# A change to a kernel

A Trainium2 kernel in raw Bass. Each change is traced through the code before it is run; then its result is given, and at the end why.

## The inputs

From the reference program:

~~~python
D_MODEL = 1024
BATCH = 1
SEQ = 512
DEPTH = 1
N_META = 16
D_MIX = 2 * D_MODEL
D_SSD = D_MIX // 2
SSD_HEAD_DIM = 64
SSD_HEADS = D_SSD // SSD_HEAD_DIM
SSD_GROUPS = 2
SSD_HEADS_PER_GROUP = SSD_HEADS // SSD_GROUPS
SSD_STATE = 128
SSD_CONV = 4
SSD_CHUNK = 256
D_XBC = D_SSD + 2 * SSD_GROUPS * SSD_STATE
D_S5 = D_MIX - D_SSD
S5_GROUP_WIDTH = 16
S5_GROUPS = D_S5 // S5_GROUP_WIDTH
S5_STATE = 64
D_FF = 4 * D_MODEL
D_IN_PROJ = D_SSD + D_XBC + SSD_HEADS + D_S5
NORM_EPS = 1e-5
DT_MIN = 0.001
DT_MAX = 0.1
_first_inputs = first_inputs
_narrow_inputs = first_inputs
DEPTH_2 = 2
CTX_LEN = 256
GRID_W = 64
CONV_DIM = 512
CONV_K = 31
NA_HEADS = 8
HEAD_DIM = 64
NA_DIM = NA_HEADS * HEAD_DIM
NA_KH_MAX = 8
NA_KW = 16
ROPE_THETA = 10000.0
FFN_DIM = 2816
FFN_CONV_K = 3
N_BRANCH = 2
EPS = 1e-6
GLU_END = 2 * CONV_DIM
QKV_END = GLU_END + 3 * NA_DIM
IN_DIM = QKV_END + N_BRANCH * D_MODEL
_drawn_inputs = setup_inputs
def setup_inputs(seed=0):
    out = dict(first_inputs(seed))
    for name, value in second_inputs(seed + 1).items():
        if name != "x":
            out[name + "_2"] = value
    return out
def setup_inputs(seed=0):
    import zlib
    import numpy as np
    out = dict(_drawn_inputs(seed))
    spreads = {}
    factors = {'lam_re': 6.675,
     'ctx_2': 2.748,
     'norm1_g_2': 8.0,
     'conv_dw_b_2': 8.0,
     'conv_ln_g_2': 8.0,
     'conv_ln_b_2': 8.0,
     'na_rpb_2': 8.0,
     'norm2_g_2': 6.392,
     'ffn_dw_b_2': 6.896,
     'final_norm_g_2': 2.837}
    for name, (base, spread) in spreads.items():
        noise = np.random.default_rng([zlib.crc32(name.encode()), seed]).standard_normal(out[name].shape)
        drawn = base * np.exp(spread * noise) if base else spread * noise
        out[name] = jnp.asarray(drawn.astype(out[name].dtype))
    for name, factor in factors.items():
        out[name] = (out[name] * factor).astype(out[name].dtype)
    return out
~~~

## The kernel

This version passes the check below. Parts that the changes do not touch are left out, as marked.

~~~python
import itertools
import math
import numpy as np
import concourse.bass as bass
import concourse.mybir as mybir
from concourse.alu_op_type import AluOpType as ALU
F32 = mybir.dt.float32
F32R = mybir.dt.float32r
ACT = mybir.ActivationFunctionType
AX = mybir.AxisListType
P = 128
DM = 1024
NT = DM // P
SEQ, N_META = 512, 16
# ... lines 15 to 22 left out
LB = 8
# ... lines 24 to 29 left out
CTX = 256
CONV, KTAP = 512, 31
PADT = KTAP // 2
# ... lines 33 to 37 left out
GW, GH = 64, 8
# ... lines 39 to 41 left out
R = 4
CREDIT = 4
U_U, U_DT, U_XBC, U_Z = 0, 8, 9, 21
# ... lines 45 to 53 stand in the diff
N_UNITS = N_B1 + N_WHOLE + 2 * N_LAYER + 8
WHOLE = (N_B1, N_B1 + N_WHOLE)
WIN_AT = [0, 1, 3, 4]
# ... lines 57 to 59 left out
    at = 0
# ... lines 61 to 72 left out
class Steps:
    def __init__(self, sem, names, first=0):
        self.sem, self.names, self.n = sem, names, len(names)
        self.first, self.taken = first, 0
    def part(self, passes):
# ... lines 78 to 80 left out
    def credit(self, eng):
        eng.nop().then_inc(self.sem, CREDIT * self.n)
    def past(self, step, i=0, back=0):
        return (i + (self.first + CREDIT - back)) * self.n + self.names.index(step) + 1
def build(nc, A, out, ud, yd, pd):
    base, K = 16640, 1024
    def at(name, shape, offset, dt=F32):
        assert base + offset + int(np.prod(shape[1:])) * 4 <= 229368, name
        return nc.alloc_sbuf_tensor_at(name, shape, dt, offset=base + offset, align_bytes=4)
# ... lines 90 to 95 left out
    every_steps = []
# ... lines 97 to 110 left out
    O_HL = O_HH + 16 * K
# ... lines 112 to 114 left out
    O_C = O_HL + 16 * K
# ... lines 116 to 118 left out
    O_M = O_V + NVEC * 4
    mod = at("mod", [P, 2, 48, 2], O_M)
    cs = at("cs", [P, 8, 2], O_M + 768)
    gm = at("gm", [P, 2, 2, 8, 2], O_M + 832)
    O_KC = -(-(base + O_M + 832 + 256) // 64) * 64 - base
# ... lines 124 to 129 stand in the diff
    ones512 = cst[:, CONST["ones512"]:CONST["ones512"] + P]
    tri = cst[:, CONST["tri"]:CONST["tri"] + P]
    rot = cst[:, CONST["rot"]:CONST["rot"] + P]
# ... lines 133 to 142 left out
    unit_done = [sem(f"unit_done{s}") for s in range(R)]
    acc_free = [sem(f"acc_free{s}") for s in range(R)]
# ... lines 145 to 164 left out
    def ada_worked(eng, u):
        s, rnd = ada_slot(u)
        if u < ADA_RAW:
            eng.wait_ge(lo_done[s], rnd + 1)
        else:
            eng.wait_ge(ada_used, u - ADA_RAW + 1)
# ... lines 171 to 182 left out
    def split_hi(act, g, i=0, rb=0):
        if g >= N_UNITS or whole(g):
            return
        s, rnd = slot(g, i, rb)
        act.wait_ge(landed[s], (raw_round(g, i, rb) + 1) * 16)
        act.wait_ge(unit_done[s], rnd + 1)
        act.activation(whi[:, s], wraw[:, s], ACT.Copy).then_inc(hi_done[s], 1)
# ... lines 190 to 233 left out
        for kt in range(nk):
# ... lines 235 to 239 left out
        for kt in range(nk):
# ... lines 241 to 244 left out
    def pe_quad(pe, g, i, rb, xh, xl, T, nk=8, hi=None, lo=None, wide=False, c0=0, more=None, between=None, held=None, early=None):
        tail = nk - 2
        def product(j, w, x, kt, start=False, stop=False):
# ... lines 248 to 253 left out
        if whole(g):
# ... lines 255 to 264 left out
            for j in range(R):
# ... lines 266 to 269 left out
                last.then_inc(unit_done[slot(g + j, i, rb)[0]], 1)
# ... lines 271 to 274 left out
        for kt in range(tail):
# ... lines 276 to 302 left out
        for j in range(R):
# ... lines 304 to 312 left out
            if slot(g + j)[0] != held:
                last.then_inc(unit_done[slot(g + j, i, rb)[0]], 1)
    def read_out(g, i=0, rb=0, back=0):
        return slot(g, i, rb)[1] + 2 - back
# ... lines 317 to 323 stand in the diff
    ntt = at("ntt", [P, 2, TM], NS + 16 * TM)
    nst = at("nst", [P, 2, 5], NS + 24 * TM)
    n_sq, n_acc, n_sum, n_root, n_rec, n_row, n_t, n_hi, n_lo, n_fin = (
        steps("norm_square", "sq"), steps("norm_squares_added", "acc"), steps("norm_sum", "sum"),
# ... lines 328 to 334 left out
    def norm_square(act, n, kt, src, T, ready):
        ready(act, kt)
        if kt >= 2 or n:
            act.wait_ge(n_acc.sem, n_acc.past("acc", squares(n) + kt - 2))
        act.activation(nsq[:, kt % 2, 0:T], src(kt), ACT.Square).then_inc(n_sq.sem, 1)
    def norm_add(dve, n, kt, T):
        a = nacc[:, 0:T]
        dve.wait_ge(n_sq.sem, n_sq.past("sq", squares(n) + kt))
        if kt == 0:
            if n:
                dve.wait_ge(n_sum.sem, n_sum.past("sum", n - 1))
            dve.tensor_copy(a, nsq[:, 0, 0:T]).then_inc(n_acc.sem, 1)
        else:
            dve.drain()
            dve.tensor_tensor(a, a, nsq[:, kt % 2, 0:T], ALU.add).then_inc(n_acc.sem, 1)
    def norm_act(act, n, T, eps, split=True, shift=None, dst=None, sums=6, one=False, between=None):
# ... lines 351 to 353 left out
        if T > 512:
            act.wait_ge(n_row.sem, n_row.past("row", n))
            act.activation(flat(nrs[:, 0:T], T), ps[:, 6:8, 0:HALF], ACT.Copy).then_inc(n_root.sem, 1)
# ... lines 357 to 361 left out
    def norm_root_act(act, n, T, eps, sums=6):
        act.wait_ge(n_sum.sem, n_sum.past("sum", n))
# ... lines 364 to 373 left out
    def norm_hi_act(act, n, kt, T, shift=None, dst=None, one=False):
# ... lines 375 to 377 left out
    def raw_hi_act(act, n, kt, src, g, dst):
        act.activation(dst[:, kt, 0:SEQ], src(kt), ACT.Copy, scale=g(kt)).then_inc(n_hi.sem, 1)
# ... lines 380 to 387 left out
    def keep_busy(pe, bank, n):
        for _ in range(n):
            pe.matmul(ps[:, bank, 0:2 * P], ident, cst[:, 0:2 * P], start=True, stop=True)
# ... lines 391 to 393 left out
    def norm_last_sums_pe(pe, n, T):
        pe.wait_ge(n_acc.sem, n_acc.past("acc", squares(n) + NT - 2))
# ... lines 396 to 401 left out
    def norm_sums_pe(pe, n, T, bank=6):
# ... lines 403 to 436 left out
        for kt in range(NT):
# ... lines 438 to 447 left out
        for kt in range(NT):
# ... lines 449 to 503 left out
    def proj_act(act):
        for m in range(NT):
            s, rnd = slot(U_U + m)
            act.wait_ge(unit_done[s], rnd + 2)
            if m >= 2:
                act.wait_ge(s_uw[m % 2], 16 * (m // 2))
            act.activation(uk[:, m % 2].rearrange("p k (a c) -> p a c k", a=2),
                           ps[:, 2 * s:2 * s + 2, 0:HALF].rearrange("p a (c k) -> p a c k", k=LB), ACT.Copy).then_inc(acc_free[s], 1)
# ... lines 512 to 515 left out
        act.wait_ge(unit_done[s], rnd + 2)
# ... lines 517 to 527 left out
        for m in range(XBC_TILES):
            s, rnd = slot(U_XBC + m)
            act.wait_ge(unit_done[s], rnd + 2)
# ... lines 531 to 538 left out
        def z_body(i):
            for j in range(4):
                s, rnd = slot(U_Z + j, i, 1)
                act.wait_ge(unit_done[s], rnd + 2)
# ... lines 543 to 573 left out
        for c in range(PHASES_DVE):
            s5_phases(dve, c)
    s_cs = sem("silu_c")
# ... lines 577 to 619 stand in the diff
        dve.drain()
        for l in range(2):
            for k, off in ((0, 8), (1, 32)):
                g = colr(f"n{k + 1}{l}", 8).unsqueeze(2).to_broadcast([P, 8, 2])
                dve.tensor_scalar(gm[:, l, k], mod[:, l, off:off + 8], 1.0, None, ALU.add)
# ... lines 625 to 628 left out
    XS = O_HC + 16 * K
# ... lines 630 to 702 left out
    def ssd_sums_pe(pe, c):
        pe.wait_ge(d_sq.sem, d_sq.past("sq", c - 1))
        for kt in range(NT):
            last = pe.matmul(ps[:, 4, c - 1:c], xbc[:, kt, chunk(c)], ones[:, 0:1], start=kt == 0, stop=kt == NT - 1)
        if c == NCH - 1:
            last.then_inc(n_sum.sem, 1)
    def ssd_pe(pe):
# ... lines 710 to 716 stand in the diff
            if c > 2:
                ada_turn(pe, c - 3)
            if c > 1:
                ssd_y_pe(pe, c - 1, 0)
                if c > 2:
                    pe.wait_ge(f_r.sem, f_r.past("ada", c - 3))
                ada(0, 2)
            ssd_rows_pe(pe, c, 2)
            if c > 1:
# ... lines 726 to 739 stand in the diff
        for g in range(2):
            ssd_y_pe(pe, NCH - 1, g)
# ... lines 742 to 752 left out
    def ssd_keep_act(act, c):
# ... lines 754 to 756 left out
        act.activation(btok[:, :], ps[:, 2, 0:256].rearrange("p (a b) -> p a b", a=2), ACT.Copy).then_inc(d_bt.sem, 1)
# ... lines 758 to 788 left out
        for kt in range(NT):
# ... lines 790 to 823 left out
        last = dve.tensor_tensor(xdt[:, :], ps[:, 0:2].rearrange("p a (h d) -> p (a h) d", d=HEAD),
                                 adt[:, c, 1].unsqueeze(2).to_broadcast([P, 16, HEAD]), ALU.mult)
# ... lines 826 to 882 left out
        for kt in range(NT):
# ... lines 884 to 911 left out
        dve.wait_ge(n_sum.sem, n_sum.past("sum", n))
# ... lines 913 to 933 left out
    ba = at("ba", [P, 2, 4, LB, 16], Z1 + 21888)
    bat = at("bat", [P, 2, 4, P], Z1 + 25984)
# ... lines 936 to 947 left out
    ka = [at("ka0", [16, 8, LB, 16], Z2 + 15296), at("ka1", [16, 8, LB, 16], O_HL + 12 * K)]
    dd = at("dd", [16, 2, 8, 16], O_KC + 6208)
# ... lines 950 to 969 left out
    e_pa, e_pv = steps("s5_param_scalar", "step", "mag", "sin"), steps("s5_param_vector", "ls", "angle", "kept")
    f_tab, f_v, f_l = steps("s5_tables", "tab"), steps("s5_scan", "rot", "sp"), steps("s5_lo", "lo")
    f_hd, f_w, f_y = steps("s5_head", "bat", "k"), steps("s5_states", "w"), steps("s5_output", "y")
    f_a, f_g, f_h = steps("s5_head_copied", "bat", "kac"), steps("s5_gelu", "g"), steps("s5_hi", "hi")
# ... lines 974 to 1071 left out
        ins = eng.tensor_copy(ej[:, :, pr, LB * LB], e2[:, :, LB, pr])
# ... lines 1073 to 1076 left out
    def s5_load(sp, i):
        if i >= 3:
            sp.wait_ge(f_y.sem, f_y.past("y", i - 3))
        for k in range(LB):
            sp.dma_start(u3[i % 3][16 * k:16 * k + 16], ud[i].rearrange("(g h) (k c) -> k h g c", g=8, k=LB)[k]).then_inc(s_u3[i % 3], 16)
# ... lines 1082 to 1156 left out
    def s5_bat_pe(pe, i):
        pe.wait_ge(f_tab.sem, f_tab.past("tab", i))
        pe.wait_ge(f_r.sem, f_r.past("ada", max([a for k, a in ADA_END.items() if k <= i - 3], default=2)))
        for r in range(2):
# ... lines 1161 to 1178 stand in the diff
        pe.wait_ge(f_a.sem, f_a.past("bat", i))
        pe.wait_ge(f_v.sem, f_v.past("rot", i, 1))
        pe.wait_ge(s_u3[i % 3], 128 * (i // 3 + 1))
        for p in range(4):
            for r in range(2):
                for g in range(2):
                    last = pe.matmul(ps[64 * g:64 * g + 64, 4 + r, p * NBW:(p + 1) * NBW],
                                     bat[:, r, p, 64 * g:64 * g + 64], u3[i % 3][:, 2 * p + g, 0:NBW], start=True, stop=True)
        last.then_inc(f_w.sem, 1)
    def s5_y_pe(pe, i, between):
        n = NBW - 1
        pe.wait_ge(f_v.sem, f_v.past("sp", i))
        pe.wait_ge(f_g.sem, f_g.past("g", i, 1))
        for p in range(4):
            for r in range(2):
                for half in range(2):
                    for g in range(2):
                        h = slice(64 * g, 64 * g + 64)
                        pe.matmul(ps[64 * half:64 * half + 64, 6 + g, p * n:(p + 1) * n],
                                  cab[h, i % 2, r, p, 1 + 4 * half:5 + 4 * half].rearrange("p k h -> p (k h)"), spv[h, r, p],
                                  start=p == 0 and r == 0, stop=False)
        between()
        pe.wait_ge(f_d[i % 2], 128 * (i // 2 + 1))
        for p in range(4):
            for g in range(2):
                for half in range(2):
                    last = pe.matmul(ps[64 * half:64 * half + 64, 6 + g, p * n:(p + 1) * n],
                                     mt[:, i % 2, 2 * p + g, 64 * half:64 * half + 64], u3[i % 3][:, 2 * p + g, NB0:], start=False, stop=p == 3)
        last.then_inc(f_y.sem, 1)
    def s5_pe(pe):
        pe.wait_ge(s_m0, 1)
        s5_w_pe(pe, 0)
        g = U_GLU - 2
        pe.wait_ge(acc_free[g % R], read_out(g))
        ada_pe(pe, ADA_SSD, ADA_SSD + ADA_HEAD)
        all_freed(pe, U_GLU)
# ... lines 1215 to 1240 stand in the diff
        b = head_bank(i)
        act.wait_ge(f_hd.sem, f_hd.past("bat", i))
        for r in range(2):
            act.activation(dec[:, i % 2, r, :, 1:], s5m8[:, 4 * i:4 * i + 4].unsqueeze(2).to_broadcast([P, 4, NBW - 1]), ACT.Copy)
        act.activation(bat[:, :], ps[:, b:b + 2].rearrange("p r (q m) -> p r q m", q=4), ACT.Copy).then_inc(f_a.sem, 1)
    def s5_kernel_act(act, i):
        b = head_bank(i)
# ... lines 1248 to 1255 stand in the diff
            act.dma_start(mt[16 * k:16 * k + 16, i % 2, :, 16 * k:],
                          ka[i % 2][:, :, 0:LB - k].rearrange("p g k h -> p g (k h)")).then_inc(f_d[i % 2], 16)
    def s5_hi(act, i):
        act.wait_ge(s_yr[i], 16)
        act.activation(hhi[:, i], yf[:, i % 2], ACT.Copy).then_inc(f_h.sem, 1)
    def s5_y_out(eng, i):
        eng.wait_ge(f_g.sem, f_g.past("g", i))
        if i >= 2:
            eng.wait_ge(s_yr[i - 2], 16)
        for k in range(LB):
            eng.dma_start(yd[i % 2].rearrange("(g h) (k c) -> k h g c", g=8, k=LB)[k], yk[16 * k:16 * k + 16, i % 2]).then_inc(s_yw[y_way(i)], 16)
    def s5_act(act):
        act.wait_ge(s_m0, 1)
        for i in range(2):
            s5_bat_act(act, i)
# ... lines 1271 to 1287 stand in the diff
                s5_move(act, i + 2)
            elif i == NT - 1:
# ... lines 1290 to 1303 stand in the diff
        n = NORM["s5"]
        out_done = lambda e, kt: e.wait_ge(acc_free[(U_GLU + 2 * kt) % R], read_out(U_GLU + 2 * kt))
        src = lambda kt: s5o[:, kt]
        for m in range(NT):
            g = U_GLU + 2 * m
            split_hi(act, g + R)
            s, rnd = slot(g + 1)
            act.wait_ge(unit_done[s], rnd + 2)
            act.wait_ge(acc_free[g % R], read_out(g, 0, 0, 1))
            act.activation(sgl[:, m % 2], ps[:, s, :], ACT.Sigmoid, bias=col("b_glu", m + 8)).then_inc(acc_free[s], 1)
# ... lines 1314 to 1322 left out
    def glu_dve(dve):
        n, src = NORM["s5"], lambda kt: s5o[:, kt]
        for m in range(NT):
            g = U_GLU + 2 * m
            s, rnd = slot(g)
            dve.wait_ge(unit_done[s], rnd + 2)
# ... lines 1329 to 1339 left out
    def out2_act(act):
# ... lines 1341 to 1347 left out
        act.wait_ge(unit_done[s], rnd + 2)
        for kt in range(NT):
# ... lines 1350 to 1361 left out
        for kt in range(NT):
# ... lines 1363 to 1365 left out
    def raw_pe(pe, U, n, xh, xl, sums, late=None):
        pe_quad(pe, U, 0, 0, xh, xl, SEQ, early=sums, between=lambda: norm_rows_pe(pe, NORM[n], SEQ), **normed(n))
# ... lines 1368 to 1372 left out
        s5_bat_pe(pe, 0)
        s5_k_pe(pe, 0)
# ... lines 1375 to 1384 stand in the diff
            pe_quad(pe, U_FF + 16 * b, c, 4, xah, xal, SEQ, early=None if b else lambda: norm_sums_pe(pe, n, SEQ),
                    between=None if b else lambda: norm_rows_pe(pe, n, SEQ), **normed("mlp"))
            for j in range(4):
                pe_unit(pe, U_FF + 16 * b + 4 + j, c, 4, xah, xal, SEQ)
            if last:
                norm_sums_pe(pe, NORM["c0a"], CTX)
            pe_quad(pe, U_FF + 16 * b + 8, c, 4, hhi, hlo, SEQ, hi=lambda pe, kt: pe.wait_ge(m_h.sem, m_h.past("hi", c * 8 + (8 * b + kt))),
                    lo=lambda pe, kt: pe.wait_ge(m_l.sem, m_l.past("lo", c * 8 + (8 * b + kt))))
            if last:
                norm_rows_pe(pe, NORM["c0a"], CTX)
# ... lines 1395 to 1399 left out
    def mlp_act(act, context):
        act.dma_start(resc[:, :], A["ctxT"]).then_inc(s_c, 16)
        first = NORM["c0a"]
        def chunk(c):
            for m in range(8):
                act.wait_ge(acc_free[(U_FF + m) % R], read_out(U_FF + m, c, 4))
                act.wait_ge(m_l.sem, m_l.past("lo", c * 8 + m, 2))
                act.activation(rv[:, m % 2], rl[:, m % 2], ACT.Square).then_inc(m_v.sem, 1)
                split_hi(act, U_FF + m + R, c, 4)
                act.wait_ge(m_v.sem, m_v.past("v", c * 8 + m))
                act.activation(hhi[:, m], rv[:, m % 2], ACT.Copy).then_inc(m_h.sem, 1)
                for kt in (2 * m, 2 * m + 1) if c is LAST and m < 4 else ():
                    norm_square(act, first, kt, context.src, CTX, lambda e, kt: e.wait_ge(s_c, 16))
# ... lines 1413 to 1420 left out
        for kt in range(NT):
# ... lines 1422 to 1426 left out
    def mlp_dve(dve, context):
        first = NORM["c0a"]
        r = raw_row_dve(dve, NORM["mlp"])
        def scaled(c, m):
            s, rnd = slot(U_FF + m, c, 4)
            dve.wait_ge(unit_done[s], rnd + 2)
            dve.wait_ge(m_v.sem, m_v.past("v", c * 8 + m, 2))
            dve.scalar_tensor_tensor(rl[:, m % 2], ps[:, s, :], 0.0, r, ALU.max, ALU.mult).then_inc(acc_free[s], 1)
        def chunk(c):
            scaled(c, 0)
            for m in range(8):
# ... lines 1438 to 1440 left out
                dve.tensor_tensor(hlo[:, m], rv[:, m % 2], hhi[:, m].bitcast(F32), ALU.subtract).then_inc(m_l.sem, 1)
# ... lines 1442 to 1451 left out
        norm_rec_dve(dve, first, CTX)
        for m in range(R):
            add_unit_dve(dve, N_B1 - 8 + m, 0, 0, m, res, SEQ)
        norm_scale_dve(dve, first, context.src, CTX, context.gain(0), context.modv(0), one=True)
        for m in range(R, NT):
            add_unit_dve(dve, N_B1 - 8 + m, 0, 0, m, res, SEQ)
            norm_add(dve, NORM["final1"], m - R, SEQ)
# ... lines 1459 to 1496 stand in the diff
    shared = {}
    U_KV = N_B1 + N_WHOLE + N_LAYER
    class Pass:
        def __init__(self, key, layer, lat, U):
            self.key, self.l, self.lat, self.U = key, layer, lat, U
            self.T = SEQ if lat else CTX
# ... lines 1503 to 1561 left out
    def kv_act(act, p, then):
        n = then.norm(0)
        for kt in range(NT):
            norm_square(act, n, kt, then.src, then.T, SUMS[then.key + "a"])
        for j in range(4):
            s, rnd = slot(p.U + j)
            act.wait_ge(unit_done[s], rnd + 2)
# ... lines 1569 to 1582 left out
        for kt in range(NT):
# ... lines 1584 to 1616 left out
        for kt in range(NT):
# ... lines 1618 to 1620 left out
        for kt in range(NT):
# ... lines 1622 to 1642 left out
    def scores_pe(pe, p, n):
        hp, j = divmod(n, p.nj)
        qT, kT, vT = heads[hp]
# ... lines 1646 to 1648 left out
        for part in range(2 if p.lat else 1):
# ... lines 1650 to 1667 left out
    def values_pe(pe, p, n):
        hp, j = divmod(n, p.nj)
        qT, kT, vT = heads[hp]
# ... lines 1671 to 1834 left out
    def post_dve(dve, p, i):
        h, k = divmod(i, 3) if p.lat else (i, 2)
        qT, kT, vT = heads[h]
# ... lines 1838 to 1994 left out
        def product(g, w, x, kt, start=False, stop=False):
# ... lines 1996 to 2035 left out
        for kt in range(2):
# ... lines 2037 to 2119 left out
    def ffn_pe(pe, p, q):
        for U, D, t0, n in ffn_units(p):
            up = U if t0 else U + R
            more = (xchi, xclo) if q else None
# ... lines 2124 to 2147 left out
        for kt in range(nk):
# ... lines 2149 to 2155 left out
        pe_quad(pe, D, 0, 0, h2hi, h2lo, T, nk, more=(hi, lo), **ready)
# ... lines 2157 to 2173 left out
        for kt in range(NT):
# ... lines 2175 to 2177 left out
        for kt in range(NT):
# ... lines 2179 to 2192 left out
        for kt in range(NT):
# ... lines 2194 to 2197 left out
        norm_scale_dve(dve, n, c1.src, CTX, c1.gain(0), c1.modv(0), (xkhi, xklo), also=lambda kt: add(1) if kt == 2 else add(2) if kt == 5 else None)
# ... lines 2199 to 2217 left out
        for kt in range(NT):
# ... lines 2219 to 2222 left out
        for kt in range(NT):
# ... lines 2224 to 2231 left out
        for kt in range(NT):
# ... lines 2233 to 2277 left out
    def ffn_dve(dve, p, q):
# ... lines 2279 to 2281 left out
        for U, D, t0, n in ffn_units(p):
            def gate(m):
# ... lines 2284 to 2287 left out
                dve.tensor_tensor(gated[:, j, 0:W], f[:, j, 1] if q else fs[:, j, 0, 0:T], f[:, j, 0, 0:W], ALU.mult).then_inc(p.f_v.sem, 1)
                dve.wait_ge(p.f_h.sem, p.f_h.past("hi", t0 + m))
                dve.tensor_tensor(hl[:, m, 0:W], gated[:, j, 0:W], h[:, m, 0:W].bitcast(F32), ALU.subtract).then_inc(p.f_v.sem, 1)
            for m in range(n):
                t, j = t0 + m, m % 2
                for k, name in enumerate("ag"):
                    s = slot(U + 2 * m + k)[0]
                    dve.wait_ge(p.f_a.sem, p.f_a.past(name, t))
# ... lines 2296 to 2324 left out
        for kt in range(NT):
# ... lines 2326 to 2335 left out
    def norm_all(eng, p, k):
# ... lines 2337 to 2339 left out
        def act_part(act):
# ... lines 2341 to 2343 left out
            norm_act(act, n, p.T, "eps6", True, shift, dst=(xkhi, xklo) if p.key == "c1" else None, sums=None if name == "l1b" else 6)
        def dve_part(dve):
            if name in SUMS:
                for kt in range(NT):
# ... lines 2348 to 2361 stand in the diff
            sp.dma_start(pm[:, 0:3], A["s5_lam"]).then_inc(s_5in, 16)
            for h in range(4):
                sp.dma_start(xin[:, 2 * h:2 * h + 2], A["x0T"][:, 2 * h:2 * h + 2]).then_inc(s_in[h], 16)
            def load(g, row, i=0, rb=0):
                s = g % R
                if whole(g - R):
                    sp.wait_ge(unit_done[s], slot(g, i, rb)[1] + 1)
                elif g >= R:
                    sp.wait_ge(lo_done[s], freed_round(g, i, rb))
                sp.dma_start(wraw[:, s], A["stream"][row]).then_inc(landed[s], 16)
# ... lines 2372 to 2377 left out
            sp.dma_start(bin5[:, :], A["s5_bc"][:, 0:2]).then_inc(s_5b, 16)
            sp.dma_start(cst[:, 256:], A["consts"][:, 256:]).then_inc(s_more, 16)
            segment(R, R, U_OUT1 - R)
            sp.wait_ge(e_pv.sem, e_pv.past("kept"))
            sp.wait_ge(e_pa.sem, e_pa.past("mag"))
            sp.dma_start(pd, kept[:, :]).then_inc(s_kept, 16)
            segment(U_OUT1, U_OUT1, R)
            def unit_worked(sp, g):
                s, rnd = slot(g)
                sp.wait_ge(unit_done[s], rnd + 2)
            def load_ada(u):
                s, rnd = ada_slot(u)
                if u < ADA_RAW:
                    sp.wait_ge(lo_done[s], rnd)
                    sp.dma_start(wraw[:, s], A["w_ada"][u]).then_inc(landed[s], 16)
                    return
                if rnd:
                    sp.wait_ge(ada_used, u - ADA_RAW - RA + 1)
                else:
                    unit_worked(sp, U_OUT1 + R + (s - U_OUT1) % R)
                sp.dma_start(wada[:, s], A["w_ada"][u]).then_inc(ada_landed[s], 16)
# ... lines 2399 to 2401 left out
            sp.wait_ge(s_kept, 16)
            sp.wait_ge(n_lo.sem, n_lo.past("lo", 2 * NT - 1))
            sp.wait_ge(d_sq.sem, d_sq.past("sq", NCH - 2))
            sp.dma_start(ks[:, :], pd).then_inc(s_back, 16)
            sp.dma_start(cc5[:, :], A["s5_bc"][:, 2:4]).then_inc(s_5c, 16)
            sp.wait_ge(n_sum.sem, n_sum.past("sum", NORM["ssd"]))
            sp.dma_start(d5[:, :], A["s5_d"]).then_inc(s_5c, 16)
            for b in range(2):
                sp.wait_ge(s_uw[b], 16 * (NT // 2))
            for i in range(2):
                s5_load(sp, i)
# ... lines 2413 to 2424 stand in the diff
            s5_y_back(sp, NT - 1)
            segment(U_GLU + R, U_GLU + R, N_B1 - U_GLU - R)
# ... lines 2427 to 2433 left out
            for kt in range(0, NT, 2):
                sp.wait_ge(n_fin.sem, n_fin.past("fin", NT + kt + 1))
                sp.dma_start(out[:, kt:kt + 2], res[:, kt:kt + 2]).then_inc(s_out, 16)
            sp.wait_ge(s_out, 16 * (NT // 2))
        @block.tensor
        def _(pe):
            pe.wait_ge(s_cst, 32)
            keep_busy(pe, 5, 6)
            norm_sums_pe(pe, NORM["mix"], TM)
            keep_busy(pe, 5, 4)
            norm_rows_pe(pe, NORM["mix"], TM)
            keep_busy(pe, 5, 4)
            proj_pe(pe)
            ssd_pe(pe)
            keep_busy(pe, 5, 4)
            raw_pe(pe, U_OUT1, "ssd", hhi, hlo, lambda: raw_sums_ssd(pe), lambda: s5_first_pe(pe))
            s5_pe(pe)
            add_pe(pe, U_GLU, 4, hhi, hlo, SEQ, hi=lambda pe, kt: glu_hi_pe(pe, kt),
                   lo=lambda pe, kt: pe.wait_ge(f_l.sem, f_l.past("lo", kt)))
            raw_pe(pe, U_OUT2, "s5", xah, xal, lambda: norm_sums_pe(pe, NORM["s5"], SEQ))
            keep_busy(pe, 5, 4)
            mlp_pe(pe)
            for p in passes:
                if p.key == "c1":
                    kv_pe(pe, p, passes[3])
                    continue
                mix_pe(pe, p)
                merge_pe(pe, p)
                if p.one:
                    pe_quad(pe, p.U + 44, 0, 0, m1, mlo, p.T, hi=lambda pe, kt: pe.wait_ge(p.m_w.sem, p.m_w.past("w", kt)))
                    norm_rows_pe(pe, passes[1].norm(0), SEQ)
                    for j in range(R):
                        pe_unit(pe, p.U + 48 + j, 0, 0, m1, mlo, p.T)
                elif p.l == 0:
                    out_latent_pe(pe, p, passes[0])
                    ffn_pe(pe, p, passes[0])
                else:
                    add_pe(pe, p.U + 44, 2, mhi, mlo, p.T, hi=lambda pe, kt: pe.wait_ge(p.m_h.sem, p.m_h.past("hi", kt)),
                           lo=lambda pe, kt: pe.wait_ge(p.m_l.sem, p.m_l.past("lo", kt)))
                    keep_busy(pe, 5, 6)
                    norm_last_sums_pe(pe, p.norm(1), p.T)
                    norm_rows_pe(pe, p.norm(1), p.T)
                    keep_busy(pe, 6, 2)
                    ffn_pe(pe, p, None)
            keep_busy(pe, 5, 3)
            norm_last_sums_pe(pe, NORM["final2"], SEQ)
            norm_rows_pe(pe, NORM["final2"], SEQ)
        @block.scalar
        def _(act):
            act.dma_start(cst[:, 0:256], A["consts"][:, 0:256]).then_inc(s_cst, 16)
            act.dma_start(vec[:, :], A["vecs"]).then_inc(s_cst, 16)
            s5_exp_act(act)
            for kt in range(NT):
                norm_square(act, NORM["mix"], kt, lambda kt: xin[:, kt], TM, lambda e, kt: e.wait_ge(s_in[kt // 2], 16))
            act.wait_ge(s_cst, 32)
            root_ahead(act)
            for g in range(2):
                split_hi(act, g)
            norm_act(act, NORM["mix"], TM, "eps5", between=lambda: [split_hi(act, g) for g in (2, 3)])
            s5_sin_act(act)
            act.activation(cs[:, :], colr("c", 16).rearrange("p (k c) -> p k c", c=2), ACT.Silu).then_inc(s_cs, 1)
            proj_act(act)
            ssd_act(act)
            act.dma_start(res[:, :], A["x0T"][:, :, N_META:]).then_inc(s_x, 16)
            norm_root_act(act, NORM["ssd"], SEQ, "eps5", 4)
            act_units(act, U_OUT1, 1)
            s5_act(act)
            glu_act(act)
            out2_act(act)
            mlp_act(act, passes[0])
            for p in passes:
                if p.key == "c1":
                    kv_act(act, p, passes[3])
                    continue
                mix_act(act, p)
                merge_act(act, p, passes[1])
                if p.one:
                    out_context_act(act, p, passes[1])
                elif p.l == 0:
                    out_latent_act(act, p, passes[0])
                    ffn_act(act, p, passes[0])
                else:
                    add_norm_act(act, p.U + 44, p.norm(1), p.src, p.T)
                    norm_all("act", p, 1)(act)
                    ffn_act(act, p, None)
            norm_act(act, NORM["final2"], SEQ, "eps6", split=False, sums=None)
        @block.vector
        def _(dve):
            s5_param_dve(dve)
            for kt in range(NT):
                norm_add(dve, NORM["mix"], kt, TM)
            dve.wait_ge(s_cst, 32)
            norm_dve(dve, NORM["mix"], lambda kt: xin[:, kt], TM, g1("g_mix"))
            proj_dve(dve)
            ssd_dve(dve)
            dve.wait_ge(s_x, 16)
            s5_begin_dve(dve)
            norm_rec_dve(dve, NORM["ssd"], SEQ)
            r = raw_row_dve(dve, NORM["ssd"])
            for m in range(R):
                add_unit_dve(dve, U_OUT1 + m, 0, 0, m, res, SEQ, r=r)
            dve.wait_ge(s_back, 16)
            dve.wait_ge(s_5c, 32)
            s5_tables(dve, 0)
            for m in range(R, NT - 1):
                add_unit_dve(dve, U_OUT1 + m, 0, 0, m, res, SEQ, r=r)
            dve.drain()
            s5_tables(dve, 1)
            add_unit_dve(dve, U_OUT1 + NT - 1, 0, 0, NT - 1, res, SEQ, r=r)
            dve.drain()
            s5_dve(dve)
            ada_dve(dve)
            glu_dve(dve)
            out2_dve(dve)
            mlp_dve(dve, passes[0])
            for p in passes:
                if p.key == "c1":
                    kv_dve(dve, p, passes[3])
                    continue
                mix_dve(dve, p)
                merge_dve(dve, p, passes[1])
                if p.one:
                    out_context_dve(dve, p, passes[1])
                elif p.l == 0:
                    out_latent_dve(dve, p, passes[0])
                    ffn_dve(dve, p, passes[0])
                else:
                    add_norm_dve(dve, p.U + 44, p.norm(1), p.res, p.T, gate=p.modv(2))
                    norm_all("dve", p, 1)(dve)
                    ffn_dve(dve, p, None)
# ... lines 2564 to 2569 stand in the diff
            split_lo(pool, U_DT + R)
            pool_units(pool, U_XBC, 5)
            ssd_pool(pool)
            pool_units(pool, U_OUT1, 1)
            for i in range(NT - 1):
                s5_y_out(pool, i)
                s5_y_back(pool, i)
            for g in range(U_GLU, U_GLU + R):
                split_lo(pool, g)
            pool_units(pool, U_GLU, (N_B1 - U_GLU) // R - 1)
            for p in passes:
                if p.key == "c1":
                    pool_units(pool, p.U, 2)
                else:
                    mix_pool(pool, p)
                    if p.one:
                        for j in range(R):
                            split_lo(pool, WHOLE[1] + j)
                    else:
                        pool_units(pool, p.U + 36, 20 if p is passes[-1] else 21)
# ... lines 2590 to 2611 left out
    return c
def tiles(w):
    k, m = w.shape
    return w.reshape(k // P, P, m // P, P).transpose(2, 1, 0, 3)
def rows_of_512(w):
    n, k, m = w.shape
    w = w.reshape(n, k // P, P, m // 1536, 3, 512).transpose(0, 3, 1, 4, 2, 5)
    return w.reshape(-1, 2, P, 512).transpose(0, 2, 1, 3).reshape(-1, P, 8, P)
def unit_stream(a):
    units = []
    def add(w):
        w = w.reshape(P, -1)
        if w.shape[1] < 8 * P:
# ... lines 2625 to 2629 left out
    for part in (w[:, o_dt + 16:], dt, w[:, DM:o_dt], w[:, :DM]):
        for u in tiles(part):
# ... lines 2632 to 2703 left out
def window_bias(rpb):
# ... lines 2705 to 2708 left out
    rows = np.arange(GH)
# ... lines 2710 to 2748 left out
~~~

## The check

Each version is built for the chip and then run in the instruction-level simulator with its race detector on. The run must end, and the outputs must be finite and agree with the reference within bounds. A version can fail by a data race, a semaphore race, a deadlock, NaN or inf, wrong values, a read of memory that it has not written, or a refusal by the build. The simulator fills memory that was never written with NaN and refuses most reads of bytes that still belong to an earlier tile.

## Change 1, to the kernel above

~~~diff
--- before.py
+++ after.py
@@ -45,9 +45,12 @@
 U_OUT1, U_GLU, U_OUT2, U_FF = 29, 37, 53, 61
 N_B1 = U_FF + 4 * 16
 N_ADA = 2 * 48
-ADA_SSD = 36
+ADA_SSD = 48
 ADA_HEAD = 4
 ADA_RAW = ADA_SSD + ADA_HEAD
+ADA_S5 = [8, 8, 8, 8, 8, 4, 0]
+ADA_AT = [ADA_RAW + sum(ADA_S5[:i]) for i in range(8)]
+assert ADA_AT[7] == N_ADA
 RA = 8
 N_LAYER = 20 + 24 + 8 + 16 + 8 + 16 + 8 + 12 + 8
 N_WHOLE = 52
@@ -124,6 +127,7 @@
     kctx = at("kctx", [P, 4, CTX], O_KC)
     vctx = at("vctx", [P, 2, CONV], O_KC + 4 * K)
     SC = O_KC + 8 * K
+    SA = SC + (-SC) % 512
     ps = nc.alloc_psum_tensor("ps", [P, 8, 512], F32)
     ident = cst[:, CONST["ident"]:CONST["ident"] + P]
     ones = cst[:, CONST["ones"]:CONST["ones"] + P]
@@ -317,7 +321,7 @@
     def all_freed(eng, U):
         for s in range(R):
             eng.wait_ge(acc_free[s], (U - 1 - s) // R + 2 if U > s else 1)
-    NS = SC + 32 * K
+    NS = SA + 32 * K
     nsq = at("nsq", [P, 2, TM], NS)
     nacc = at("nacc", [P, TM], NS + 8 * TM)
     nrs = at("nrs", [P, TM], NS + 12 * TM)
@@ -577,43 +581,43 @@
     ar = at("ar", [P, 512], O_C + 4 * CONST["keep"])
     s_ar = sem("ada_rows_zeroed")
     f_c, f_r = steps("ada_turned", "cols"), steps("ada_scalar", "rows", "ada")
-    def ada_bank(a):
-        return 3 if a < ADA_SSD // 12 else 2 + a % 2
     def ada_pe(pe, first, last):
         for u in range(first, last):
-            a, j = divmod(u, 12)
+            j = u % 16
             s, rnd = ada_slot(u)
+            if j == 0 and u > ADA_SSD:
+                pe.wait_ge(f_r.sem, f_r.past("rows", u // 16 - 1))
             pe.wait_ge((landed if u < ADA_RAW else ada_landed)[s], (rnd + 1) * 16)
             w = (wraw if u < ADA_RAW else wada)[:, s].rearrange("p (k a) m -> p k (a m)", k=2)
             for h in range(2):
-                kt, part = divmod(2 * j + h, 3)
-                ins = pe.matmul(ps[32 * part + 32:32 * part + 34, ada_bank(a), :], cs[:, kt], w[:, h], start=kt == 0, stop=kt == 7)
+                kt, part = divmod(2 * j + h, 4)
+                ins = pe.matmul(ps[32 * part:32 * part + 2, 3, :], cs[:, kt], w[:, h], start=kt == 0, stop=kt == 7)
             ins.then_inc(lo_done[s] if u < ADA_RAW else ada_used, 1)
     def ada_rows(act, a):
-        for part in range(3):
-            ada_worked(act, 12 * a + 9 + part)
+        for u in range(16 * a + 12, 16 * a + 16):
+            ada_worked(act, u)
         act.wait_ge(f_c.sem, f_c.past("cols", a, 1))
-        for part in range(3):
-            h = slice(32 * part + 32, 32 * part + 34)
-            ins = act.activation(ar[h], ps[h, ada_bank(a), :], ACT.Copy)
+        for part in range(4):
+            h = slice(32 * part, 32 * part + 2)
+            ins = act.activation(ar[h], ps[h, 3, :], ACT.Copy)
         ins.then_inc(f_r.sem, 1)
     def turned_bank(a):
-        return 3 if a < ADA_SSD // 12 else 0
+        return 3 if a < ADA_SSD // 16 else 0
     def ada_cols(act, a):
         act.wait_ge(f_c.sem, f_c.past("cols", a))
-        cols = ps[:, turned_bank(a), 0:24].rearrange("p (j a c) -> p a j c", j=4, a=3)
-        act.activation(mod[:, :].rearrange("p l m c -> p (l m c)")[:, 24 * a:24 * a + 24].rearrange("p (a j c) -> p a j c", a=3, j=4),
+        cols = ps[:, turned_bank(a), 0:32].rearrange("p (j a c) -> p a j c", j=4, a=4)
+        act.activation(mod[:, :].rearrange("p l m c -> p (l m c)")[:, 32 * a:32 * a + 32].rearrange("p (a j c) -> p a j c", a=4, j=4),
                        cols, ACT.Copy).then_inc(f_r.sem, 1)
     def ada_turn(pe, a):
         pe.wait_ge(f_r.sem, f_r.past("rows", a))
         pe.wait_ge(f_r.sem, f_r.past("ada", a, 1))
-        pick = ident[:, 32:].rearrange("p (a b) -> p a b", a=3)[:, :, 0:2]
+        pick = ident.rearrange("p (a b) -> p a b", a=4)[:, :, 0:2]
         for j in range(4):
-            ins = pe.matmul(ps[:, turned_bank(a), 6 * j:6 * j + 6], ar[:, j * P:(j + 1) * P], pick, start=True, stop=True)
+            ins = pe.matmul(ps[:, turned_bank(a), 8 * j:8 * j + 8], ar[:, j * P:(j + 1) * P], pick, start=True, stop=True)
         ins.then_inc(f_c.sem, 1)
-    ADA_END = {1: 3, 3: 4, 4: 5, 6: 6, 7: 7}
+    ADA_END = {1: 3, 3: 4, 5: 5}
     def ada_dve(dve):
-        dve.wait_ge(f_r.sem, f_r.past("ada", NT - 1))
+        dve.wait_ge(f_r.sem, f_r.past("ada", N_ADA // 16 - 1))
         for l in range(2):
             b = colr(f"bada{l}", 48).unsqueeze(2).to_broadcast([P, 48, 2])
             dve.tensor_tensor(mod[:, l], mod[:, l], b, ALU.add)
@@ -710,7 +714,7 @@
         ssd_prologue_pe(pe)
         ssd_turn_pe(pe, 0)
         for c in range(1, NCH):
-            a = 12 * (c - 2)
+            a = 16 * (c - 2)
             ada = lambda b, e: ada_pe(pe, a + b, a + e) if c > 1 else None
             ssd_rows_pe(pe, c, 0)
             ssd_rows_pe(pe, c, 1)
@@ -726,14 +730,14 @@
                 ada(2, 4)
                 ssd_y_pe(pe, c - 1, 1)
             ssd_rows_pe(pe, c, 3)
-            ada(4, 6)
+            ada(4, 8)
             if c == 1:
                 ssd_state_pe(pe, 0)
             ssd_turn_pe(pe, c)
-            ada(6, 9)
+            ada(8, 12)
             if c < NCH - 1:
                 ssd_state_pe(pe, c)
-            ada(9, 12)
+            ada(12, 16)
             if c == 1:
                 pe.wait_ge(d_exps.sem, d_exps.past("exps"))
                 pe.wait_ge(s_ar, 1)
@@ -1161,18 +1165,22 @@
             for p in range(4):
                 last = pe.transpose(ps[:, head_bank(i) + r, p * P:(p + 1) * P], ba[:, r, p].rearrange("p k h -> p (k h)"), ident)
         last.then_inc(f_hd.sem, 1)
+    def kernel_out(i, p, g):
+        if g and i:
+            return ps[0:16, 6 + p // 2, 256 + p % 2 * P:256 + (p % 2 + 1) * P]
+        return ps[0:16, head_bank(i) + 2 + g, p * P:(p + 1) * P]
     def s5_k_pe(pe, i):
         pe.wait_ge(f_a.sem, f_a.past("kac", i, 1))
         def lags(p, r):
             for g in range(2):
                 h = slice(64 * g, 64 * g + 64)
-                last = pe.matmul(ps[0:16, head_bank(i) + 2 + g, p * P:(p + 1) * P], ba[h, r, p, LB - 1],
+                last = pe.matmul(kernel_out(i, p, g), ba[h, r, p, LB - 1],
                                  cab[h, i % 2, r, p, 0:8].rearrange("p k h -> p (k h)"), start=r == 0, stop=r == 1)
             return last
         for p in range(4):
             lags(p, 0)
             for g in range(2):
-                pe.matmul(ps[0:16, head_bank(i) + 2 + g, p * P:p * P + 16], ident[0:16, 0:16], dd[:, i % 2, 2 * p + g], start=False, stop=False)
+                pe.matmul(kernel_out(i, p, g)[:, 0:16], ident[0:16, 0:16], dd[:, i % 2, 2 * p + g], start=False, stop=False)
             last = lags(p, 1)
         last.then_inc(f_hd.sem, 1)
     def s5_w_pe(pe, i):
@@ -1215,26 +1223,23 @@
         s5_bat_pe(pe, 1)
         s5_k_pe(pe, 1)
         for i in range(NT):
-            a = ADA_SSD + ADA_HEAD + 8 * i
-            more = lambda b, e: ada_pe(pe, a + b, a + e) if i + 1 < NT else None
+            def more(b, e):
+                if i + 1 < NT:
+                    ada_pe(pe, min(ADA_AT[i] + b, ADA_AT[i + 1]), min(ADA_AT[i] + e, ADA_AT[i + 1]))
             more(0, 2)
-            s5_y_pe(pe, i, lambda: more(2, 3))
-            more(3, 4)
+            s5_y_pe(pe, i, lambda: more(2, 4))
             if i + 1 < NT:
                 s5_w_pe(pe, i + 1)
-            more(4, 5)
+            if i not in ADA_END:
+                more(4, 6)
             if i + 2 < NT:
                 s5_bat_pe(pe, i + 2)
-                more(5, 7)
                 s5_k_pe(pe, i + 2)
-            else:
-                more(5, 7)
             if i in ADA_END:
-                pe.wait_ge(f_a.sem, f_a.past("bat", min(i + 2, NT - 1)))
-                if i == NT - 1:
-                    keep_busy(pe, 1, 8)
+                more(4, 6)
+                pe.wait_ge(f_a.sem, f_a.past("bat", i + 2))
                 ada_turn(pe, ADA_END[i])
-            more(7, 8)
+            more(6, 8)
     def head_bank(i):
         return 0 if i else 4
     def s5_bat_act(act, i):
@@ -1248,8 +1253,14 @@
         act.wait_ge(f_hd.sem, f_hd.past("k", i))
         if i >= 2:
             act.wait_ge(f_d[i % 2], 128 * (i // 2))
-        act.activation(ka[i % 2][:, :].rearrange("p (q g) k h -> p g q (k h)", g=2),
-                       ps[0:16, b + 2:b + 4].rearrange("p g (q m) -> p g q m", q=4), ACT.Copy).then_inc(f_a.sem, 1)
+        k = ka[i % 2][:, :].rearrange("p (q g) k h -> p g q (k h)", g=2)
+        if i:
+            act.activation(k[:, 0], ps[0:16, b + 2].rearrange("p (q m) -> p q m", q=4), ACT.Copy)
+            ins = act.activation(k[:, 1].rearrange("p (a q) m -> p a q m", a=2),
+                                 ps[0:16, 6:8, 256:512].rearrange("p a (q m) -> p a q m", q=2), ACT.Copy)
+        else:
+            ins = act.activation(k, ps[0:16, b + 2:b + 4].rearrange("p g (q m) -> p g q m", q=4), ACT.Copy)
+        ins.then_inc(f_a.sem, 1)
     def s5_move(act, i):
         act.wait_ge(f_a.sem, f_a.past("kac", i))
         for k in range(LB):
@@ -1271,17 +1282,15 @@
             s5_kernel_act(act, i)
             s5_move(act, i)
         for i in range(NT):
-            if i in ADA_END:
-                ada_rows(act, ADA_END[i])
             if i == NT - 1:
-                for g in range(U_GLU, U_GLU + R - 1):
-                    split_hi(act, g)
-                ada_cols(act, ADA_END[i])
+                split_hi(act, U_GLU + 2)
             act.wait_ge(f_y.sem, f_y.past("y", i))
             if i >= 2:
                 act.wait_ge(s_yw[i % 2], 128 * (i // 2))
             act.activation(yk[:, i % 2].rearrange("p (q g) c -> p g q c", g=2),
                            ps[:, 6:8, 0:4 * (NBW - 1)].rearrange("p g (q c) -> p g q c", q=4), ACT.Gelu).then_inc(f_g.sem, 1)
+            if i in ADA_END:
+                ada_rows(act, ADA_END[i])
             if i + 2 < NT:
                 s5_bat_act(act, i + 2)
                 s5_kernel_act(act, i + 2)
@@ -1290,14 +1299,17 @@
                 split_hi(act, U_GLU + R - 1)
             if i:
                 s5_hi(act, i - 1)
-            if i in ADA_END and i + 1 < NT:
+            if i in ADA_END:
                 ada_cols(act, ADA_END[i])
+            if i == NT - 2:
+                for g in range(U_GLU, U_GLU + 2):
+                    split_hi(act, g)
         s5_hi(act, NT - 1)
-    sgl = at("sgl", [P, 2, SEQ], SC + 16 * K)
-    s5o = at("s5o", [P, NT, SEQ], SC)
+    sgl = at("sgl", [P, 2, SEQ], SA + 16 * K)
+    s5o = at("s5o", [P, NT, SEQ], SA)
     def glu_hi_pe(pe, kt):
         if kt == 1:
-            pe.wait_ge(f_r.sem, f_r.past("ada", NT - 1))
+            pe.wait_ge(f_r.sem, f_r.past("ada", N_ADA // 16 - 1))
         pe.wait_ge(f_h.sem, f_h.past("hi", kt))
     def glu_act(act):
         act.wait_ge(f_l.sem, f_l.past("lo", NT - 1))
@@ -1375,10 +1387,10 @@
     def raw_sums_ssd(pe):
         for c in range(1, NCH):
             ssd_sums_pe(pe, c)
-    rl = at("rl", [P, 2, SEQ], SC)
+    rl = at("rl", [P, 2, SEQ], SA)
     LAST = 3
     m_v, m_h, m_l = steps("mlp_square", "v"), steps("mlp_hi", "hi"), steps("mlp_lo", "lo")
-    rv = at("rv", [P, 2, SEQ], SC + 4 * K)
+    rv = at("rv", [P, 2, SEQ], SA + 4 * K)
     def mlp_pe(pe):
         n = NORM["mlp"]
         def chunk(c, b, last=False):
@@ -1459,38 +1471,38 @@
         for m in range(R, NT):
             norm_add(dve, NORM["final1"], m, SEQ)
         norm_rec_dve(dve, NORM["final1"], SEQ)
-    heads = [(at(f"qT{h}", [P, SEQ], SC + 8 * K * h), at(f"kT{h}", [P, 6 * P], SC + 8 * K * h + 2 * K),
-              at(f"vT{h}", [P, 6, P], SC + 8 * K * h + 5 * K)) for h in range(4)]
+    heads = [(at(f"qT{h}", [P, SEQ], SA + 8 * K * h), at(f"kT{h}", [P, 6 * P], SA + 8 * K * h + 2 * K),
+              at(f"vT{h}", [P, 6, P], SA + 8 * K * h + 5 * K)) for h in range(4)]
     pex = at("pex", [P, 2, SEQ], O_HH)
     pT = at("pT", [P, 2, SEQ], O_HH + 4 * K)
     raw = at("raw", [P, 2, SEQ], O_HH + 12 * K)
     vraw = at("vraw", [P, SEQ], O_HL + 14 * K)
-    biasb = at("biasb", [P, 4, 2, 2 * P], SC + 40 * K + 768)
+    biasb = at("biasb", [P, 4, 2, 2 * P], SA + 40 * K + 512)
     ct = at("ct", [P, SEQ], O_C + 4 * CONST["keep"])
-    sm = at("sm", [P, 3, 4], SC + 48 * K + 768)
-    lst = at("lst", [P, 2, 4], SC + 48 * K + 832)
-    ahead = at("ahead", [P, 1], SC + 48 * K + 864)
-    ub = at("ub", [P, 4, SEQ + 2 * PADT], SC + 32 * K)
+    sm = at("sm", [P, 3, 4], SA + 48 * K + 512)
+    lst = at("lst", [P, 2, 4], SA + 48 * K + 576)
+    ahead = at("ahead", [P, 1], SA + 48 * K + 608)
+    ub = at("ub", [P, 4, SEQ + 2 * PADT], SA + 32 * K)
     co = at("co", [P, 4, SEQ], O_HL)
-    cn = at("cn", [P, 4, SEQ], SC + 32 * K)
+    cn = at("cn", [P, 4, SEQ], SA + 32 * K)
     gs = at("gs", [P, 2, SEQ], O_HH + 8 * K)
-    mhi = at("mhi", [P, NT, SEQ], SC, F32R)
-    m1 = at("m1", [P, NT, SEQ], SC)
-    mlo = at("mlo", [P, NT, SEQ], SC + 16 * K, F32R)
-    gt = at("gt", [P, 2 * NT, SEQ], SC)
-    mv = at("mv", [P, 2, SEQ], SC + 40 * K)
-    fa = at("fa", [P, 2, 2, SEQ], SC)
-    fs = at("fs", [P, 2, 2, SEQ], SC + 8 * K)
+    mhi = at("mhi", [P, NT, SEQ], SA, F32R)
+    m1 = at("m1", [P, NT, SEQ], SA)
+    mlo = at("mlo", [P, NT, SEQ], SA + 16 * K, F32R)
+    gt = at("gt", [P, 2 * NT, SEQ], SA)
+    mv = at("mv", [P, 2, SEQ], SA + 40 * K)
+    fa = at("fa", [P, 2, 2, SEQ], SA)
+    fs = at("fs", [P, 2, 2, SEQ], SA + 8 * K)
     h2hi = at("h2hi", [P, 8, SEQ + CTX], O_HH, F32R)
-    h2lo = at("h2lo", [P, 8, SEQ + CTX], SC, F32R)
-    xchi = at("xchi", [P, NT, CTX], O_KC, F32R)
+    h2lo = at("h2lo", [P, 8, SEQ + CTX], SA, F32R)
+    xchi = at("xchi", [P, NT, CTX], SA - 8 * K, F32R)
     xclo = at("xclo", [P, NT, CTX], O_HL + 8 * K, F32R)
-    f2 = at("f2", [P, 2, 2, SEQ + CTX], SC + 32 * K)
-    g2 = at("g2", [P, 2, SEQ + CTX], SC + 24 * K)
-    xkhi = at("xkhi", [P, NT, CTX], SC + 24 * K, F32R)
+    f2 = at("f2", [P, 2, 2, SEQ + CTX], SA + 32 * K)
+    g2 = at("g2", [P, 2, SEQ + CTX], SA + 24 * K)
+    xkhi = at("xkhi", [P, NT, CTX], SA + 24 * K, F32R)
     xklo = at("xklo", [P, NT, CTX], O_HL + 8 * K, F32R)
     gv = at("gv", [P, 4, CTX], O_HH)
-    lsq = at("lsq", [P, 4, SEQ], SC + 40 * K)
+    lsq = at("lsq", [P, 4, SEQ], SA + 40 * K)
     lmu = at("lmu", [P, SEQ], O_HH)
     s_bias = [sem(f"attn_bias_landed{j}") for j in range(4)]
     x_done, x_added = sem("last_context_products"), sem("last_context_added")
@@ -2348,14 +2360,6 @@
                     norm_add(dve, n, kt, p.T)
             norm_dve(dve, n, p.src, p.T, p.gain(k), True, shift, dst=(xkhi, xklo) if p.key == "c1" else None)
         return {"act": act_part, "pe": lambda pe: norm_pe(pe, n, p.T), "dve": dve_part}[eng]
-    with nc.Block() as setup:
-        @setup.gpsimd
-        def _(pool):
-            for s in every_steps:
-                s.credit(pool)
-            for s in range(R):
-                pool.nop().then_inc(unit_done[s], 1)
-                pool.nop().then_inc(acc_free[s], 1)
     with nc.Block() as block:
         @block.sync
         def _(sp):
@@ -2413,12 +2417,13 @@
             for u in range(ADA_SSD, ADA_RAW):
                 load_ada(u)
             for i in range(NT):
-                a = ADA_SSD + ADA_HEAD + 8 * i
-                for j in range(8):
-                    if i + 1 < NT:
-                        load_ada(a + j)
-                    if j == 3 and i + 2 < NT:
-                        s5_load(sp, i + 2)
+                n = ADA_S5[i] if i + 1 < NT else 0
+                for j in range(min(n, 4)):
+                    load_ada(ADA_AT[i] + j)
+                if i + 2 < NT:
+                    s5_load(sp, i + 2)
+                for j in range(4, n):
+                    load_ada(ADA_AT[i] + j)
                 if i == NT - 3:
                     segment(U_GLU, U_GLU, R)
             s5_y_out(sp, NT - 1)
@@ -2564,6 +2569,12 @@
             norm_dve(dve, NORM["final2"], rsrc, SEQ, g1("gf2"), split=False)
         @block.gpsimd
         def _(pool):
+            early = [e_pa, e_pv, n_acc, n_sq, n_sum]
+            for s in early + [s for s in every_steps if s not in early]:
+                s.credit(pool)
+            for s in range(R):
+                pool.nop().then_inc(unit_done[s], 1)
+                pool.nop().then_inc(acc_free[s], 1)
             for g in range(R):
                 split_lo(pool, g)
             pool_units(pool, U_U, 2)
~~~

### Trace

1. Hunks, in order.
 - Constants: `ADA_SSD` 36 to 48; `ADA_S5` and `ADA_AT` schedule the S5-phase units.
 - `SA`, and later many scratch addresses from `SC` to `SA` (SBUF only).
 - `ada_pe`/`ada_rows`/`ada_cols`/`ada_turn`: groups of 12 units and 3 parts become 16 units and 4 parts. All accumulate in PSUM bank 3; turned bank is 3 or 0; semaphores `f_r`, `f_c`.
 - `ADA_END` and `ada_dve`: six groups.
 - `ssd_pe`: 16 units per chunk.
 - `kernel_out`: for `i` ≥ 1 the g=1 kernel moves from bank 3 to banks 6 and 7, columns 256 on.
 - `s5_pe`: new unit placement, `keep_busy` removed.
 - `s5_kernel_act`: two copies when `i` ≥ 1.
 - `s5_act`: `ada_rows` after the Gelu, `split_hi` calls moved. `glu_hi_pe`: last index.
 - The setup block is removed; its credits move to the head of the Pool stream.
 - Sync loop: loads follow `ADA_S5`.

2. Schedule arithmetic. `ADA_RAW` = 52; `ADA_AT` = 52, 60, 68, 76, 84, 92, 96, 96. The assert holds (96). Sync loads 8,8,8,8,8,4 units; PE consumes [0,2),[2,4),[4,6),[6,8) clipped to `ADA_AT[i+1]`. At i=5, 92..95 go in `more(0,2)` and `more(2,4)`, and the rest clip to nothing. At i=7 `more` does nothing. The counts agree.

3. Does a group overwrite bank 3 before it is read? Unit 64 has j=0 and u > 48, so PE waits `f_r.past("rows", 3)`. It is the first unit of `more(4,6)` at i=1, after bat and k for i=3. ACT produces rows(3) after Gelu(1), which needs y(1), already issued. Units 60..63 precede that y's completion. Group 4 ends at 79 = 76+3, in `more(2,4)` at i=3; group 5 ends at 95 at i=5. No circular wait appears there. The turn waits for `bat` of i+2, whose PE transposes are earlier; bank 0 has then been read. `s5_bat_pe(i+2)` waits for the matching `ada` before reusing bank 0: for index 4, keys ≤ 1 give group 3. Closed.

4. Does the SSD part fit? `a = 16*(c-2)`; c=2 issues units 0..15. The pieces 0-2, 2-4, 4-8, 8-12, 12-16 cover all. The wait `f_r.past("ada", c-3)` stands before `ada(0, 2)` for c > 2, so bank 3's turned columns are read first. Closed on the printed lines.

5. Output shape of the modulation. `mod` holds 2*48*2 = 192 columns per partition; six groups of 32 give 192. The four 8-column products fill 0:32. `pick` takes ident columns 32*part + {0,1}, which match rows 32*part + {0,1} of `ar`. Output starts at 0, 32, 64, 96 are all legal column tiles by the Trainium skill's tensor engine page. Closed.

6. Credits without a block barrier. Can a wait pass early? The first `norm_add` waits `n_sq` ≥ 4+1 = 5. ACT can issue only squares 0 and 1 before waiting on `n_acc` ≥ 5, so without the credit `n_sq` reaches at most 2. With the credit and one square it is 5. The additions commute. `unit_done[s]` ≥ 1 for round 0: PE's own first increment needs `split_hi`, which needs that 1, so only the credit can meet it. The credit nops have no wait in front of them, so Pool cannot block there. A late credit only delays. No race or deadlock is found for the printed waits.

7. Scratch layout. `ub` takes 4*542*4 = 8672 bytes from SA+32K and ends at SA+40K+480, below `biasb` at +512. `biasb` takes 8192 and ends at SA+48K+512 = `sm`. `sm` (48 bytes) ends at +560, below `lst` at +576; `lst` (32) ends at +608 = `ahead`. `xchi` at SA-8K ends at SA. The growth over the old layout is at most 448-256 = 192 bytes; the total cannot be formed from the printed lines.

8. The kernel in banks 6 and 7. The y columns end at 4*(NBW-1), and `kernel_out` starts at 256. With start=True the Trainium skill's PSUM page clears bits over the whole bank and quadrant, but y(i) is finished on the in-order PE before k(i+2), and y(i+1) opens with its own start. Sums survive.

9. Can k(i+2) write bank 6 while Gelu(i) reads it? `s5_k_pe(i+2)` waits `f_a.past("kac", i+2, 1)`, which is kac(i+1), copied before Gelu(i) on ACT. `s5_y_pe(i+1)` waits for g(i), but it comes later on PE. `s5_bat_pe` waits only for `tab` and `ada`. So the ordering would have to come through `f_tab` from the DVE tables, whose lines are left out. This is a possible bank collision in quadrant 0; bytes are disjoint. It stays open, since the deciding DVE waits are not printed.

10. Who arranges the weights that `ada_pe` now reads? The host function has no hunk: `w.reshape(n, k // P, P, m // 1536, 3, 512).transpose(0, 3, 1, 4, 2, 5)`, then pairs by `.reshape(-1, 2, P, 512)`. Its row order is layer, group of 1536 columns, kt, part of 3. For m = 6144 that is 2*4*8*3 = 192 rows, or 96 units: exactly the old `divmod(2 * j + h, 3)` with 12 units a group, so this is the `w_ada` packing by shape, though its call is left out.

11. First units under the new reading `divmod(2 * j + h, 4)`. Unit 0: (kt0, part0), (kt0, part1), in agreement. Unit 1, h=0: stored kt0, part 2, and read as the same. Unit 1, h=1: stored kt1, part 0 (row 3), but read as kt0, part 3. So `cs[:, 0]` multiplies rows 128..255 of the weights and adds into the wrong output block. Middle, unit 12: stored as group 1, kt0, parts 0 and 1; read as group 0, kt6, parts 0 and 1. Last, unit 95, h=1: row 191 is kt7, part 2 of stored group 7; read as kt7, part 3 of group 5. Could the total cancel? No: each contraction mixes column blocks and pairs k tiles with other k tiles of `cs`.

12. Is the effect visible? `mod` feeds `gm` and the gates and shifts of both layers (`context.modv`, `gate=p.modv(2)`), hence the final output. All values are finite and every byte is written, so nothing stops the run.

13. Weighing. The mispacked adaptive weights are certain on every schedule and yield finite wrong modulation. The bank 6 overlap of step 9 is only possible and depends on unprinted DVE waits; it would be a data race if unordered. Schedule, credits and layout close. The forecast is a run that ends with outputs away from the reference.

Verdict before the run: it gives wrong values (chance of passing: 6 in 100).

### Result

The version failed with a data race.

~~~text
PsumBankConflict: PSUM bank conflict (core 0): PE WRITE(ps) and the earlier Activation READ(ps) both use PSUM bank 6, partitions 0-31, and nothing orders them: the earlier instruction is Activation instruction #309 and engine PE is only synchronized with Activation instructions through #296.
Prior Instruction I-14138 : ACT Activation out=[dt.float32@ka1_124_set+128:[[1024, 16], [256, 4], [1, 128]]] in=[dt.float32@ps_set+3328:[[4096, 16], [512, 2], [1, 256]], 0, 1, 0] func=ActivationFunctionType.Copy  update:S[s5_head_copied]++1
Current Instruction I-2531 :  PE Matmult wait:S[s5_gelu]>=4 out=[dt.float32@ps_set+3072:[[4096, 64], [1, 64]]] in=[dt.float32@spv_114_set:[[512, 64], [1, 64]], dt.float32@cab_109_set+16:[[2304, 64], [1, 64]]] start_tensor_calc=True stop_tensor_calc=False tile_size=(64, 64) tile_position=(0, 0) 
~~~

## Trying a fix

The message's earlier access, Activation #309, reads bank 6 at element 3328, column 256, into `ka1`: the second copy of `s5_kernel_act(1)`. The PE write waits only for `s5_gelu` at 4, so it opens `s5_y_pe(0)`, at column 0. PE has followed Activation only through #296. `kernel_out` put the g=1 kernel into the banks of y without any wait for its copy. So y(i) must wait for kac(i+1); for the last i, kac(NT-1). At the same sharing, `s5_k_pe(i)` must wait for Gelu(i-2), step 9's open overlap. Waits keep the intended bank layout. Separately, steps 10 and 11 show `rows_of_512` still packing groups of 1536 in three parts; the new reader needs 2048 in four.

~~~diff
--- before.py
+++ after.py
@@ -1172,4 +1172,5 @@
     def s5_k_pe(pe, i):
         pe.wait_ge(f_a.sem, f_a.past("kac", i, 1))
+        pe.wait_ge(f_g.sem, f_g.past("g", i, 2))
         def lags(p, r):
             for g in range(2):
@@ -1197,4 +1198,5 @@
         n = NBW - 1
         pe.wait_ge(f_v.sem, f_v.past("sp", i))
+        pe.wait_ge(f_a.sem, f_a.past("kac", min(i + 1, NT - 1)))
         pe.wait_ge(f_g.sem, f_g.past("g", i, 1))
         for p in range(4):
@@ -2627,5 +2629,5 @@
 def rows_of_512(w):
     n, k, m = w.shape
-    w = w.reshape(n, k // P, P, m // 1536, 3, 512).transpose(0, 3, 1, 4, 2, 5)
+    w = w.reshape(n, k // P, P, m // 2048, 4, 512).transpose(0, 3, 1, 4, 2, 5)
     return w.reshape(-1, 2, P, 512).transpose(0, 2, 1, 3).reshape(-1, P, 8, P)
 def unit_stream(a):
~~~

Both directions of the sharing of banks 6 and 7 are now ordered. No circular wait appears: kac(i+1) follows k(i+1), which PE issues before y(i), and Gelu(i-2) needs only y(i-2), issued before k(i). For i = 0 and 1 the Gelu counts are 3 and 4, met by the credit. The packing still gives 96 units, 16 a group. The remaining risk is another user of `rows_of_512`, or a later unordered access in left-out lines. Chance of passing: 75 in 100.

The patched version passed the check.

The run confirms that the message is gone and outputs agree; the patched version was not run on a chip. The y wait cures the reported pair and gives up y's overlap with that copy. No run tested the Gelu wait or the packing line alone. The forecast's "needs only y(i-2)" is false: from Gelu(2) on there is also `act.wait_ge(s_yw[i % 2], 128 * (i // 2))`, and earlier ACT work precedes it.

## Why change 1 failed

The rule is bank by quadrant, from the Trainium skill's PSUM page: disjoint columns do not help, since PE's partitions 0-63 and ACT's 0-15 share quadrant 0. Before the change, the g=1 kernel for `i` ≥ 1 used bank 3, away from the y banks. If the accesses overlap on a chip, the page gives `PSUM_COLLISION` and wrong reads, so a run on a chip can go wrong (none was made).

The trace in hindsight. Step 8 stopped too early. It checked has_written bits and PE's own order, and ended with "Sums survive", without asking whether ACT had yet read `kernel_out`. The waits printed before the first matmul of `s5_y_pe` do not name `kac`.

Step 9 had the right banks and a possible second hole, k(i+2) against Gelu(i), but never turned the pair round to y(i) against kac(i+1). The patched version adds a wait for step 9's hole too; whether left-out DVE waits already closed it is not shown.

Steps 10 and 11 named a further fault, the 1536 by 3 packing read as four parts. The patched version packs 2048 by 4 and its values agree, so that fault likely was real, but the first run stopped at the bank conflict and its effect was not run alone. The call that packs `w_ada` is among the lines left out.

Step 12's "nothing stops the run" was false: finite values and written bytes say nothing about the order of two engines on a bank. Step 13 therefore forecast the wrong kind of failure.

To carry over. When a change moves a PSUM result into a bank that another product uses, check both directions between engines: each access of one engine to that bank × quadrant against each pending access of another engine to it, reads and disjoint columns included, and evaluate the wait values at the first trip, where a credit may meet them.
